# A change to a kernel

A Trainium2 kernel in Tile. Each change is traced through the code before it is run; then its result is given, and at the end why.

## The inputs

From the reference program:

~~~python
D_MODEL = 1024
BATCH = 1
SEQ = 2048
DEPTH = 1
DEC_BATCH = 8
DEC_SEQ = 1
PAST_LEN = 16384
PAGE_SIZE = 128
MIX_W = D_MODEL
GROUP_W = MIX_W // 2
RET_HEADS = 4
RET_DK = GROUP_W // RET_HEADS
RET_DV = GROUP_W // RET_HEADS
HG_HEADS = 4
HG_DK = GROUP_W // HG_HEADS
HG_DV = GROUP_W // HG_HEADS
N_IN_COLS = 8 * GROUP_W
CHUNK = 64
ROPE_BASE = 10000.0
NORM_EPS = 1e-6
kernel_name = "retention_hgrn2_parallel_heads_step"
_drawn_inputs = setup_inputs
def setup_inputs(seed: int = 0) -> dict:
    key = jax.random.key(seed)
    ks = jax.random.split(key, 12)
    f32 = jnp.float32
    return {
        "x_prompt": jax.random.normal(ks[0], (BATCH, SEQ, D_MODEL), f32),
        "x_sample": jax.random.normal(ks[1], (DEC_BATCH, DEC_SEQ, D_MODEL), f32),
        "state_ret": 0.3 * jax.random.normal(ks[2], (DEPTH, DEC_BATCH, RET_HEADS, RET_DK, RET_DV), f32),
        "state_hgrn": 0.3 * jax.random.normal(ks[3], (DEPTH, DEC_BATCH, HG_HEADS, HG_DK, HG_DV), f32),
        "norm_g": 1.0 + 0.01 * jax.random.normal(ks[4], (DEPTH, D_MODEL), f32),
        "w_in": jax.random.normal(ks[5], (DEPTH, D_MODEL, N_IN_COLS), f32) * D_MODEL ** -0.5,
        "ret_norm_g": 1.0 + 0.01 * jax.random.normal(ks[6], (DEPTH, GROUP_W), f32),
        "hg_norm_g": 1.0 + 0.01 * jax.random.normal(ks[7], (DEPTH, GROUP_W), f32),
        "hg_lb": 0.5 * jax.random.normal(ks[8], (DEPTH + 1, GROUP_W), f32),
        "w_out": jax.random.normal(ks[9], (DEPTH, 2 * GROUP_W, D_MODEL), f32) * (2 * GROUP_W) ** -0.5 * 0.5,
        "final_norm_g": 1.0 + 0.01 * jax.random.normal(ks[10], (D_MODEL,), f32),
    }
def setup_inputs(seed=0):
    import zlib
    import numpy as np
    out = dict(_drawn_inputs(seed))
    spreads = {}
    factors = {'norm_g': 11.37, 'ret_norm_g': 63.413, 'hg_norm_g': 62.221, 'final_norm_g': 33.311}
    for name, (base, spread) in spreads.items():
        noise = np.random.default_rng([zlib.crc32(name.encode()), seed]).standard_normal(out[name].shape)
        drawn = base * np.exp(spread * noise) if base else spread * noise
        out[name] = __import__('jax').numpy.asarray(drawn.astype(out[name].dtype))
    for name, factor in factors.items():
        out[name] = (out[name] * factor).astype(out[name].dtype)
    return out
~~~

## The kernel

This version passes the check below. Parts that the changes do not touch are left out, as marked.

~~~python
from contextlib import ExitStack
import numpy as np
import concourse.bass as bass
import concourse.tile as tile
from concourse import mybir
from concourse._compat import with_exitstack
from concourse.masks import make_identity
F32 = mybir.dt.float32
F32R = mybir.dt.float32r
U8 = mybir.dt.uint8
AF = mybir.ActivationFunctionType
ALU = mybir.AluOpType
PSUM = bass.MemoryType.PSUM
DRAM = bass.MemoryType.DRAM
P = 128
D = 1024
KT = D // P
T = 2048
# ... lines 19 to 21 left out
CH = HALF // P
GW = 512
# ... lines 24 to 29 left out
PACK_AT = {n: sum(list(PACK.values())[:i]) for i, n in enumerate(PACK)}
# ... lines 31 to 34 left out
def step_kernel(ctx, tc, a, out):
# ... lines 36 to 39 left out
    xp = ctx.enter_context(tc.tile_pool(name="xp", bufs=1))
    wp = ctx.enter_context(tc.tile_pool(name="wp", bufs=3))
    rawp = ctx.enter_context(tc.tile_pool(name="rawp", bufs=6))
    edge = ctx.enter_context(tc.tile_pool(name="edge", bufs=1, side="right"))
    edge.tile([P, 120], F32, name="edge")
    ps_pj = ctx.enter_context(tc.tile_pool(name="ps_pj", bufs=2, space=PSUM))
    ps_lv = ctx.enter_context(tc.tile_pool(name="ps_lv", bufs=2, space=PSUM))
    ps_o = ctx.enter_context(tc.tile_pool(name="ps_o", bufs=2, space=PSUM))
    ps_tr = ctx.enter_context(tc.tile_pool(name="ps_tr", bufs=2, space=PSUM))
# ... lines 49 to 60 left out
    w_sums_dram = [
        {op: dr.tile([P, 4, GW], F32, tag=f"ws{n}{op}", name=f"ws{n}{op}") for op in ("T1", "T2", "T3", "T4")}
# ... lines 63 to 92 left out
    const.tile([P, 120], F32, name="fill")
# ... lines 94 to 105 left out
    def behind(f):
        last = {}
        for i in reversed(nc.cur_bb.bb.instructions):
            if i.engine in (dve.engine, act.engine, sp.engine) and i.engine not in last:
                last[i.engine] = i
                if len(last) == 3:
                    break
        with ExitStack() as es:
            for i in last.values():
# ... lines 115 to 121 left out
    def w_load():
        if len(w_ready) < len(want):
            n, j = len(w_ready), want[len(w_ready)]
            if n >= 2 * NH:
                hl = tuple(wp.tile([P, D], F32R, tag="w" + t, name=f"w{n}_{t}") for t in "hl")
# ... lines 127 to 132 left out
            w_ready.append(split(r, f"w{n}_"))
            for t, x in zip(w_ready[-1], w_kept):
                w_stores.append((n, x[n], t))
    def w_next(j):
# ... lines 137 to 141 left out
        while w_stores and w_stores[0][0] <= n:
            _, dst, t = w_stores.pop(0)
# ... lines 144 to 147 left out
    def x_alloc(blk):
        pl = x0p[0] if blk % 2 else xp
        x_cur[blk] = tuple(pl.tile([P, KT, 528], F32R, tag=f"x{t}{1 - blk % 2}", name=f"x{t}{blk}") for t in "hl")
# ... lines 151 to 161 left out
    V_ORDER = [4, 5, 6, 7, 2, 3, 0, 1]
    TOK = V_ORDER + [1, 2, 4, 5, 3, 6, 7, 0] + list(range(8))
    N_V = len(V_ORDER)
    vctx = ExitStack()
    vq = vctx.enter_context(tc.tile_pool(name="vq", bufs=1))
    vt = vctx.enter_context(tc.tile_pool(name="vt", bufs=1))
    actx = ExitStack()
    abp = actx.enter_context(tc.tile_pool(name="abp", bufs=1, side="right"))
# ... lines 170 to 173 left out
    for n, op in enumerate(("B21", "B11")):
# ... lines 175 to 178 left out
    for op in ("T2", "T3", "T1", "B22", "T4"):
# ... lines 180 to 186 left out
    def bank(shape, name, at=None):
        if at is not None:
            return ((ps_pj, ps_lv)[at]).tile(shape, F32, tag=("pj", "lv")[at], name=name)
        pl, tag = ((ps_pj, "pj"), (ps_lv, "lv"), (ps_o, "o"), (ps_tr, "tr"))[(0, 1, 2, 0, 1, 2, 3)[bank_n[0] % 7]]
        bank_n[0] += 1
        return pl.tile(shape, F32, tag=tag, name=name)
    xr = {}
    def tok_load(i):
        p = TOK[i]
        xr[i] = [rawp.tile([P, 4, 2 * P], F32, tag="raw", name=f"xr{i}{j}") for j in range(2)]
        for j, r in enumerate(xr[i]):
            src = a_dram[p] if spooled(i) else a["x_t"][p]
            sp.dma_start(r, src[:, 4 * j : 4 * j + 4])
        if spooled(i):
            sraw[i] = [rawp.tile([P, 2, 4, P], F32, tag="raw", name=f"S{n}_{i}") for n in range(2)]
            for n, r in enumerate(sraw[i]):
                sp.dma_start(r, s_dram[p][n])
    def spooled(i):
        return i >= 2 * N_V or (i >= N_V and TOK[i] not in TOK[:2])
    def same(i):
        return 0 < i < len(TOK) and TOK[i] == TOK[i - 1]
    def slot(i):
        return (i - sum(same(n) for n in range(i + 1))) % 2
    def stats(i):
        p = V_ORDER[i]
        ms = sm.tile([P, 4], F32, tag="ms", name=f"ms{p}")
        for j in range(2):
            c = 2 * p + j
            for h in range(2):
                r = vq.tile([P, GW], F32, tag="xn", name=f"xn{c}{h}", bufs=2)
# ... lines 217 to 222 left out
    def spread_dg(i):
        t = vq.tile([P, GW], F32, tag="rk", name=f"dg{i}")
        dgs[i] = [t[:, :P], t[:, P : 2 * P]]
        for dg, c in zip(dgs[i], (2 * TOK[i], 2 * TOK[i] + 1)):
            dve.tensor_scalar(dg, ident, rs_all[:, c : c + 1], None, op0=ALU.mult)
    def spread(i):
        pt = ps_tr.tile([P, 2, P], F32, tag="tr", name=f"prs{i}")
        for j, dg in enumerate(dgs[i]):
            pe.matmul(pt[:, j], ones, dg, start=True, stop=True)
        dst = vq.tile([P, GW], F32, tag="rq", name=f"rb{i}")[:, :256]
# ... lines 233 to 235 left out
    def tok_ops(i):
        r0, r1 = xr[i]
        for j, r in enumerate((r0, r1)):
# ... lines 239 to 248 left out
            if not spooled(i):
                sp.dma_start(a_dram[TOK[i]][:, kk], r)
# ... lines 251 to 253 left out
        ta, tb = (rawp.tile([P, 2, 4, P], F32, tag="raw", name=f"S{n}_{i}") for n in range(2))
        s2, s3, s1, s4 = ta[:, 0], ta[:, 1], tb[:, 0], tb[:, 1]
        dve.tensor_tensor(s1, a21, a22, op=ALU.add)
        dve.tensor_tensor(s2, s1, a11, op=ALU.subtract)
# ... lines 258 to 260 left out
        for n, t in enumerate(sraw[i]):
            sp.dma_start(s_dram[TOK[i]][n], t)
    sraw = {}
    def s_split(i, m):
        hl = split(sraw[i][m].rearrange("p s k t -> p (s k t)"), f"s{i}{m}")
        for n, op in enumerate((("S2", "S3"), ("S1", "S4"))[m]):
            sop[i, op] = [
                x[:, n * 512 : n * 512 + 512].rearrange("p (k t) -> p k t", k=4) for x in hl
            ]
    def av(i, op, k):
        if op[0] == "S":
            return [t[:, k] for t in sop[i, op]]
        if op == "A21":
            return [t[:, k] for t in a21[i]]
        return [t[:, 3 * slot(i) + ("A11", "A12", "A22").index(op), k] for t in ablk]
    def v_out(n, c, ty, src):
        half, cc = divmod(c, CH)
        sp.dma_start(vg_dram[n][half][ty][cc], src)
    PRODUCTS = [("A11", "B11"), ("A12", "B21"), ("S2", "T2"), ("S3", "T3"), ("S1", "T1"), ("S4", "B22"), ("A22", "T4")]
    def three(ps, x, w, first, last, more=False):
        for n, (xx, ww) in enumerate(((x[0], w[0]), (x[0], w[1]), (x[1], w[0]))):
            pe.matmul(
                ps, xx, ww, start=(first and n == 0), stop=(last and n == 2), skip_group_check=more
# ... lines 284 to 289 stand in the diff
        t1, t2 = (vq.tile([P, GW], F32, tag="xn", name=f"t{n}{name}", bufs=2) for n in range(2))
        u = t2.rearrange("p (h two d) -> p h two d", two=2, d=64)
        nh = GW // P
        c, sn = (
            cs[:, 64 * n : 64 * n + 64].unsqueeze(1).to_broadcast([cs.shape[0], (2 - n) * nh, 64]) for n in range(2)
        )
        np_ = cs.shape[0]
        dve.tensor_tensor(
            t1[:np_].rearrange("p (h d) -> p h d", d=64), src.rearrange("p (h d) -> p h d", d=64), c, op=ALU.mult
        )
        dve.tensor_tensor(u[:np_, :, 1], x[:, :, 0], sn, op=ALU.mult)
        dve.scalar_tensor_tensor(u[:np_, :, 0], x[:, :, 1], -1.0, sn, op0=ALU.mult, op1=ALU.mult)
        dve.tensor_tensor(dst, t1[:np_], t2[:np_], op=ALU.add)
    def rot_load(i):
        rot[i] = vq.tile([P, 2, P], F32, tag="rot", name=f"rot{i}")
        sp.dma_start(rot[i], a["rot"][TOK[i]])
    rot = {}
    def v_pair(i, after):
        n_set = i // N_V
# ... lines 309 to 315 stand in the diff
            if key:
                pl, tag = (abp, "zh0") if c % 2 else (vq, "rk")
                o = pl.tile([P, GW], F32, tag=tag, name=f"rk{c}")
                rk[c] = o
            else:
                o = vq.tile([P, GW], F32, tag="vo", name=f"vo{i}{c}{ty}", bufs=3)
            src = o if plus else ps
            if plus == "p5":
                act.activation(o, ps, AF.Copy)
                dve.tensor_tensor(o, o, box[plus], op=ALU.add)
            elif plus:
                dve.tensor_tensor(o, ps, box[plus], op=ALU.add)
            elif not n_set:
                act.activation(o, ps, AF.Copy)
            if n_set and ty:
                sg = box[plus] if plus else o
                act.activation(sg, src, AF.Sigmoid)
                dve.tensor_tensor(o, src, sg, op=ALU.mult)
            elif n_set:
                turn(o, src, rot[i][:, c - ca], f"{i}{c}")
            if n_set == 1 and ty == 0:
# ... lines 337 to 343 stand in the diff
            ps = banks[b]
            for k in range(4):
                three(ps, av(i, x, k), wv(w, k), first and k == 0, k == 3, not first)
                if k == 1:
                    for f in after.get(n - 0.5, ()):
                        f()
            if n == 0:
                keep("s1", ps)
            elif n == 1:
# ... lines 353 to 358 stand in the diff
                emit(ca + 1, 1, ps, "p5")
            elif n == 5:
                emit(ca, 1, ps, "u2")
            else:
                emit(ca + 1, 0, ps, None)
            for f in after.get(n, ()):
                f()
    q_wait = []
    def q_flip():
        c, o = q_wait.pop(0)
        pt = ps_tr.tile([P, 4, P], F32, tag="tr", name=f"pqt{c}")
        for h in range(NH):
            pe.transpose(pt[:, h], o[:, h * P : (h + 1) * P], ident)
        t = vq.tile([P, GW], F32, tag="vo", name=f"qt{c}", bufs=3)
        act.activation(t, pt.rearrange("p a b -> p (a b)"), AF.Copy)
        sp.dma_start(qt_dram[c], t)
    x0r = {}
    def tok_load0(i, k0):
        tag = {0: "s1", 4: "u2", 2: "rv", 6: "vo"}[k0]
        r = vq.tile([P, GW], F32, tag=tag, name=f"x0r{i}{k0}", bufs=3 if tag == "vo" else 1)
        x0r[i, k0] = r.rearrange("p (k t) -> p k t", k=2)
        sp.dma_start(x0r[i, k0], a["x_t"][V_ORDER[i], :, k0 : k0 + 2])
    def x_split0(i, k):
# ... lines 382 to 392 left out
    def wv_load(k, cuts=1):
        pl, tag = {3: (wp, "wh"), 7: (wp, "wl")}.get(k, (rawp, "raw"))
        wr[k] = pl.tile([P, 2, GW], F32, tag=tag, name=f"wvr{k}")
# ... lines 396 to 405 left out
    def w_sums(r0, r1):
# ... lines 407 to 410 left out
        return ("T2", r1[:, 1]), ("T3", r0[:, 1]), ("T1", r0[:, 0]), ("T4", r1[:, 0])
# ... lines 412 to 428 left out
    def wg_decode_out(n):
        t, u = (vq.tile([NB, GW], F32, tag="vo", name=f"gd{n}{ty}", bufs=3) for ty in range(2))
        for ty, x in enumerate((t, u)):
# ... lines 432 to 434 left out
        sg = vq.tile([NB, GW], F32, tag="rg", name=f"gds{n}")
# ... lines 436 to 439 left out
        r = vq.tile([NB, GW], F32, tag="rv", name=f"gdr{n}")
        rotd = vq.tile([NB, GW], F32, tag="rk", name=f"rotd{n}")[:, :P]
# ... lines 442 to 466 left out
    def wg_split(op):
        h, l = Bop[op]
        for n, r in enumerate(wg_raw[op]):
            kk = slice(2 * n, 2 * n + 2)
            hi_lo(h[:, kk], l[:, kk], r)
    def decode_inputs():
        msd = sm.tile([NB, 2], F32, tag="msd", name="msd")
        for h in range(2):
            r = vq.tile([NB, GW], F32, tag="xn", name=f"xns{h}", bufs=2)
# ... lines 476 to 480 left out
    def four(ps, x, w, first, last):
        for j in range(4):
            pe.matmul(ps[32 * j : 32 * j + x.shape[1]], x, w[:, j * 256 : j * 256 + 256], start=first, stop=last)
# ... lines 484 to 488 left out
    def decode_values_out():
        for ty in range(2):
            t = vq.tile([NB, GW], F32, tag="vo", name=f"vd{ty}", bufs=3)
# ... lines 492 to 508 left out
    def plain_out(i, c, ty, ps):
        cc = 2 * V_ORDER[i] + c
        o = vq.tile([P, GW], F32, tag="vo", name=f"vp{cc}{ty}", bufs=3)
        act.activation(o, ps, AF.Copy, scale=rs_all[:, cc : cc + 1])
        v_out(0, cc, ty, o)
    def plain_k(i, ps, c, ty, k, first, last):
        three(ps, av(i, f"A{c + 1}{k // 4 + 1}", k % 4), wv(f"B{k // 4 + 1}{ty + 1}", k % 4), first, last)
# ... lines 516 to 583 left out
    lm = vq.tile([P, GW], F32, tag="rv", name="lm")[:, : len(SMALL) * 16]
# ... lines 585 to 593 left out
    def r_load(c, x):
        rb_of[c, x] = vq.tile([P, GW], F32, tag="r" + x, name=f"r{x}{c}")
        src = qt_dram[c] if x == "q" else vg_dram["vg".index(x)][c // CH]["vg".index(x)][c % CH]
        sp.dma_start(rb_of[c, x], src)
    def r_flip(c):
        pt = ps_tr.tile([P, 4, P], F32, tag="tr", name=f"pkt{c}")
        for h, cc in enumerate(heads):
            pe.transpose(pt[:, h], rk[c][:, cc], ident)
        act.activation(zz["kT"], pt.rearrange("p a b -> p (a b)"), AF.Copy)
        for h, cc in enumerate(heads):
            act.activation(rk[c][:, cc], rk[c][:, cc], AF.Copy, scale=gkd[:, h : h + 1])
    def r_score(c):
        pa = ps_o.tile([P, 4, P], F32, tag="o", name=f"par{c}")
        for h, cc in enumerate(heads):
            pe.matmul(pa[:, h], zz["kT"][:, cc], rb_of[c, "q"][:, cc], start=True, stop=True)
        for h, cc in enumerate(heads):
            dve.scalar_tensor_tensor(zz["rA"][:, cc], pa[:, h], gk[:, h : h + 1], causal, op0=ALU.mult, op1=ALU.mult)
    def r_update(c):
        pu = ps_o.tile([P, 4, P], F32, tag="o", name=f"pur{c}")
        for h, cc in enumerate(heads):
            pe.matmul(pu[:, h], rk[c][:, cc], rb_of[c, "v"][:, cc], start=True, stop=True)
        rb_of[c, "u"] = pu
    def r_out(c):
        po = ps_o.tile([P, 4, P], F32, tag="o", name=f"por{c}")
        for h, cc in enumerate(heads):
            pe.matmul(po[:, h], zz["rA"][:, cc], rb_of[c, "v"][:, cc], start=True, stop=c == 0)
            if c:
                pe.matmul(po[:, h], rb_of[c, "q"][:, cc], zz["rS"][:, cc], start=False, stop=True)
        pu = rb_of[c, "u"]
        for h, cc in enumerate(heads):
            if c:
                dve.scalar_tensor_tensor(zz["rS"][:, cc], zz["rS"][:, cc], GAMMA[h] ** P, pu[:, h], op0=ALU.mult, op1=ALU.add)
            else:
                dve.tensor_copy(zz["rS"][:, cc], pu[:, h])
        o = vq.tile([P, GW], F32, tag="vo", name=f"obr{c}", bufs=3)
        ms = sm.tile([P, 4], F32, tag="oms", name=f"omr{c}")
        for h, cc in enumerate(heads):
            act.activation(o[:, cc], po[:, h], AF.Square, scale=P ** -0.5, accum_out=ms[:, h : h + 1])
        pool.tensor_tensor(ms, ms, epsg, op=ALU.add)
        pool.tensor_tensor(ms, ms, mhalf[:, :4], op=ALU.pow)
        for h, cc in enumerate(heads):
            dve.scalar_tensor_tensor(
                o[:, cc], po[:, h], ms[:, h : h + 1], rb_of[c, "g"][:, cc], op0=ALU.mult, op1=ALU.mult
            )
        rb_of[c, "o"] = o
    def r_turn(c):
        o = rb_of[c, "o"]
        pt = ps_tr.tile([P, 4, P], F32, tag="tr", name=f"potr{c}")
        for h, cc in enumerate(heads):
            pe.transpose(pt[:, h], o[:, cc], ident)
        for h, cc in enumerate(heads):
            act.activation(o[:, cc], pt[:, h], AF.Copy, scale=ng[:, h : h + 1])
        pool.dma_start(
            o_dram[:NH, :, c * P : (c + 1) * P].rearrange("h d t -> d h t"), o.rearrange("p (h t) -> p h t", t=P)
        )
    def r_last():
        sf = vq.tile([P, GW], F32, tag="vo", name="sf", bufs=3)
        for h, cc in enumerate(heads):
            dve.tensor_scalar(sf[:, cc], zz["rS"][:, cc], 1.0 / GAMMA[h], None, op0=ALU.mult)
        pool.dma_start(
            out["new_ret_prompt"][0, 0].rearrange("h d v -> d h v"), sf.rearrange("p (h v) -> p h v", v=P)
        )
    def r_steps(p):
        ca, cb = 2 * p, 2 * p - 1
        cb = min(cb, 2 * N_V - 1)
# ... lines 659 to 665 stand in the diff
            put(1, lambda: r_flip(cb))
# ... lines 667 to 672 stand in the diff
            put(3, lambda: r_load(ca, "q"), lambda: r_load(ca, "v"))
            d = 0 if p else 0.5
            put(3.5 + d, lambda: r_flip(ca))
            put(4 + d, lambda: r_load(ca, "g"))
            put(4.5 + d, lambda: r_score(ca), lambda: r_update(ca))
            if p:
                put(5.5, lambda: r_out(ca), lambda: r_load(ca + 1, "q"), lambda: r_load(ca + 1, "v"))
        return at
    dec = {}
    def d_load(hd):
        ty, h = divmod(hd, NH)
        S = rawp.tile([P, NB, P], F32, tag="raw", name=f"dS{hd}")
        vb = rawp.tile([P, NB, P], F32, tag="raw", name=f"dv{hd}")
        sp.dma_start(S, (a["state_ret"], a["state_hgrn"])[ty][0, :, h].rearrange("b d v -> d b v"))
        sp.dma_start(vb, vd_dram[ty, :, h * P : (h + 1) * P].partition_broadcast(P))
        dec["l", hd] = (S, vb)
    def d_mul(hd, n):
        ty, h = divmod(hd, NH)
        S, vb = dec["l", hd]
        if n == 0:
            kd = dk[:, hd].unsqueeze(2).to_broadcast([P, NB, P])
            dve.tensor_tensor(vb, vb, kd, op=ALU.mult)
        elif ty == 1:
# ... lines 696 to 712 left out
    def d_mm(hd):
# ... lines 714 to 719 left out
        else:
            e = vq.tile([P, GW], F32, tag="xn", name=f"de{hd}", bufs=2)
# ... lines 722 to 726 left out
    n_tok = len(TOK)
    SPLIT_AT = 3
    for i in range(2, n_tok):
        after = {n: [] for n in range(7)}
        m, j = i // N_V + 1, i % N_V
        if N_V <= i < 2 * N_V:
            after[3.5 if i > N_V + 1 else 4.5 if i > N_V else 5.5] = [q_flip]
        if N_V < i <= 2 * N_V:
            after.setdefault(2.5 if i < N_V + 3 else 1.5 if i < 2 * N_V else 2, []).append(q_flip)
        if i in (N_V, 2 * N_V):
            after[4 if i == N_V else 1] += [lambda m=i // N_V: wg_decode_turn(m)]
        if i == 2 * N_V:
            r_begin()
        if i >= 2 * N_V:
            for n, f in r_steps(i - 2 * N_V).items():
                after.setdefault(n, []).extend(f)
        if same(i + 1):
            for op in ("S1", "S2", "S3", "S4"):
                sop[i + 1, op] = sop[i, op]
        elif i + 1 < n_tok:
# ... lines 747 to 749 left out
            tied = behind if i >= N_V - 1 else lambda f: f()
# ... lines 751 to 755 left out
        if i + 2 < n_tok and not same(i + 2):
            at = 5 if i % N_V > 2 else 2
# ... lines 758 to 760 left out
        if i + 2 < N_V:
            after[0] += [lambda i=i: stats(i + 2)]
        if N_V <= i + 1 < n_tok:
# ... lines 764 to 767 left out
        if m < 3:
# ... lines 769 to 771 left out
            if j == 7:
                after[0] += [lambda m=m: wg_decode_out(m)]
                for n, (_, op, _) in enumerate(CHAIN):
                    after[n] = [lambda m=m, op=op: wg_fetch(m, op)] + after[n]
        if i >= N_V - 1 and j in (7, 0) and i < n_tok - 1:
            for n, (_, op, _) in enumerate(CHAIN):
                if (n + SPLIT_AT) // 7 == (j + 1) % N_V:
                    after[3 if n == 6 else (n + SPLIT_AT) % 7] += [lambda op=op: behind(lambda: wg_split(op))]
        if i == 2 * N_V + 2:
            after[0] += [lambda: d_pad(0)]
        hd = i - 2 * N_V - 2
        if 0 <= hd < NH:
            after[3] += [lambda hd=hd: d_load(hd)]
            after[4] += [lambda hd=hd: behind(lambda: d_mul(hd, 0))]
            after[6] += [lambda hd=hd: behind(lambda: d_add(hd))]
        if 0 < hd <= NH:
            after[1] += [lambda hd=hd: d_mm(hd - 1)]
        if i == n_tok - 1:
            after[0] += [w_load]
            after[0] += [lambda: x_alloc(0), lambda: x_raw.update({(0, kp): x_load(0, kp) for kp in range(4)})]
            for kp in range(4):
                after[2 + kp] += [lambda kp=kp: behind(lambda: x_split(0, kp, x_raw[0, kp]))]
            after[4] += [w_load]
        v_pair(i, after)
    ectx = ExitStack()
    rctx = ExitStack()
    pools = {}
    def scan_pools():
        vctx.close()
        pools["ep"] = ectx.enter_context(tc.tile_pool(name="ep", bufs=1, side="right"))
        pools["vp"] = ctx.enter_context(tc.tile_pool(name="vp", bufs=12))
        pools["tp"] = ctx.enter_context(tc.tile_pool(name="tp", bufs=4))
        up = pools["up"] = rctx.enter_context(tc.tile_pool(name="up", bufs=1))
# ... lines 805 to 811 stand in the diff
    }
    def seg_steps(w, half, seg, name, evac):
        t0, n, blk, b0 = seg
# ... lines 815 to 822 stand in the diff
            ps = box["ps"]
            for k in range(part * 2, part * 2 + 2):
                kk = slice(k * P, (k + 1) * P)
                for i, (ww, x) in enumerate(((wh, xh), (wh, xl), (wl, xh))):
                    pe.matmul(
                        ps, ww[:, kk], x[:, k, b0 : b0 + n],
                        start=(k == 0 and i == 0), stop=(k == KT - 1 and i == 2),
                    )
        return [(n / 400, lambda p=p: step(p)) for p in range(4)] + [(0, lambda: evac(t0, n, box["ps"]))]
    def w_load_ahead():
        while len(w_ready) < min(w_used[0] + AHEAD, len(want)):
            w_load()
    def sub_steps(half, j, name, evac, seg_list=None):
        box = []
        def w():
            if not box:
                box.append(w_next(j))
            return box[0]
        return [seg_steps(w, half, seg, name, evac) for seg in SEGS[half]]
    def values(n, half, ty, h, g):
        v = pools["vp"].tile([P, 4, P], F32, tag="v", name=f"v{n}{half}{ty}{h}{g}")
        sp.dma_start(v, vg_dram[n][half][ty][4 * g : 4 * g + 4, :, h * P : (h + 1) * P].rearrange("c t d -> t c d"))
        return v
    def hgrn_proj(half, h):
        name = f"h{half}{h}"
# ... lines 848 to 854 stand in the diff
            return u
        def evac_f(t0, n, ps):
            f, k = alloc()["f"], u["k"]
            tt = slice(t0, t0 + n)
            xr = pools["tp"].tile([P, 512], F32, tag="tmp", name=f"fx{name}{t0}")
            sg = pools["tp"].tile([P, 512], F32, tag="tmp", name=f"fs{name}{t0}")
            act.activation(sg[:, :n], ps, AF.Sigmoid)
            act.activation(xr[:, :n], ps, AF.Sigmoid, scale=-1.0)
            act.activation(f[:, tt], sg[:, :n], AF.Identity, scale=lb1[:, h : h + 1], bias=lb[:, h : h + 1])
            act.activation(k[:, tt], xr[:, :n], AF.Copy, scale=lb1[:, h : h + 1])
        def evac_q(t0, n, ps):
            f, q, qt = (alloc()[x] for x in ("f", "q", "qt"))
            tt = slice(t0, t0 + n)
            sg = pools["tp"].tile([P, 512], F32, tag="tmp", name=f"qs{name}{t0}")
            act.activation(sg[:, :n], ps, AF.Sigmoid)
            dve.tensor_tensor(q[:, tt], ps, sg[:, :n], op=ALU.mult)
            m = min(t0 + n, HALF)
            dve.tensor_tensor(qt[:, t0:m], q[:, t0:m], f[:, t0:m], op=ALU.mult)
        steps = [
            sub_steps(half, HF * NH + h, "f" + name, evac_f),
            sub_steps(half, HQ * NH + h, "q" + name, evac_q),
        ]
        return u, steps
    def tail_steps(half, hd, acol, qcol, vcol, kT, decay, box, eps, gcol, name, ksb, ns):
# ... lines 879 to 890 left out
        def uu(g):
            st = st_tile()
            pu = ps_lv.tile([P, 4, P], F32, tag="lv", name=f"pu{name}{g}")
# ... lines 894 to 932 left out
        return dict(k0=lambda: kt(0), k1=lambda: kt(1), u0=lambda: uu(0), u1=lambda: uu(1),
                    o0=lambda: oo(0), o1=lambda: oo(1), t0=lambda: tr(0), t1=lambda: tr(1))
# ... lines 935 to 945 left out
    def hgrn_rec(half, h, u):
# ... lines 947 to 950 left out
        box = {}
        vcol, gcol = (lambda c, n=n: box[n, c // 4][:, c % 4] for n in "vg")
        def load():
# ... lines 954 to 965 left out
        def products():
            box["fp"] = pools["ep"].tile([P, HALF], F32, tag="fp", name=f"fp{name}")
            for li in range(len(LEVELS)):
                two = spans(li).rearrange("p (n two) -> p n two", two=2)
                dve.tensor_tensor(spans(li + 1), two[:, :, 0], two[:, :, 1], op=ALU.mult)
            box["dec"] = sm.tile([P, CH], F32, tag="dec", name=f"dec{name}")
            dve.tensor_copy(box["dec"], spans(len(LEVELS)))
# ... lines 973 to 983 left out
        def keep(li):
            b = LEVELS[li]
            ss = pools["ep"].tile([P, 3 * 512], F32, tag="kept", name=f"kept{name}{li}")
            act.activation(ss[:, 512:], k[:, :HALF], AF.Copy)
            act.activation(
                ss[:, :512].rearrange("p (n b) -> p n b", b=b), views(b)[0][:, :, 1, :], AF.Copy
            )
            box["kept"] = ss
            update(li)
# ... lines 993 to 998 left out
                    if ss is None:
                        kk = k[:, at : at + 32]
                        n0 = (c * 4 + i) * m
                        qq = views(b)[0][:, n0 : n0 + m, 1, :]
                    else:
                        kk = ss[:, 512 + at : 512 + at + 32]
                        qq = ss[:, at // 2 : at // 2 + 16]
                    pe.matmul(dst[32 * i : 32 * i + 32, c], kk, qq, start=True, stop=True)
        def put(src, li):
            b = LEVELS[li]
            m = 32 // (2 * b)
            mk = lmask[:, li * 16 : (li + 1) * 16].rearrange("p (n b) -> p n b", b=b)
            dve.copy_predicated(
                box["Ab"].rearrange("p c (n two b) -> p c n two b", two=2, b=b)[:, :, :, 1, :],
                mk.unsqueeze(1).to_broadcast([P, CH, m, b]),
                src,
            )
        def scores0():
            box["Ab"] = pools["up"].tile([P, CH, 32], F32, tag="Ab", name=f"Ab{name}")
            pa = ps_lv.tile([P, CH, 2, 32], F32, tag="lv", name=f"pa{name}")
            for c in range(CH):
                for i in range(4):
# ... lines 1021 to 1027 stand in the diff
            put(pa[:, :, 1].rearrange("p c (n two b) -> p c n two b", two=2, b=1)[:, :, :, 1, :], 0)
            keep(1)
        def level(li, n):
            b = LEVELS[li + n]
            if n == 0:
                box["pl"] = ps_lv.tile([P, 2, CH, 16], F32, tag="lv", name=f"pl{name}{li}")
                small(box["pl"][:, 0], li, box["kept"])
            else:
                small(box["pl"][:, 1], li + 1)
                update(li + 1)
            put(box["pl"][:, n].rearrange("p c (n b) -> p c n b", b=b), li + n)
            if n:
                keep(li + 2)
        def scores3():
            p5 = ps_lv.tile([P, CH, 32], F32, tag="lv", name=f"pl{name}5")
            p6 = ps_lv.tile([64, CH, 64], F32, tag="lv", name=f"pl{name}6")
            ss = box["kept"]
            for c in range(CH):
                for i in range(2):
                    at = c * P + 64 * i
                    pe.matmul(
                        p5[64 * i : 64 * i + 32, c], ss[:, 512 + at : 512 + at + 32],
                        ss[:, at // 2 : at // 2 + 32], start=True, stop=True,
                    )
            for c in range(CH):
                pe.matmul(
                    p6[:, c], k[:, c * P : c * P + 64], qt[:, c * P + 64 : (c + 1) * P],
                    start=True, stop=True,
                )
            update(6)
            for i in (0, 64):
                act.activation(A[i : i + 32, :, i + 32 : i + 64], p5[i : i + 32], AF.Copy)
            act.activation(A[0:64, :, 64:128], p6, AF.Copy)
            for i in range(4):
                pp = slice(32 * i, 32 * i + 32)
                act.activation(A[pp, :, pp], box["Ab"][pp], AF.Copy)
        t = tail_steps(
            half, hd, lambda c: A[:, c], lambda c: qt[:, c * P : (c + 1) * P], vcol, k,
            lambda c: box["dec"][:, c : c + 1], box, EPS, gcol, name, {}, CH,
        )
        def begin():
            box["old"] = keep_state(half, hd, name)
# ... lines 1070 to 1076 stand in the diff
                (0.6, t["t0"]), (0.73, t["t1"]), (0.73, last)]
        if half == 0:
            levels.insert(0, (0.0, lambda: collect(h, u)))
        return levels, rest
    def collect(h, u):
        for dst, key in ((dq, "q"), (dk, "k"), (df, "f")):
            dve.tensor_copy(dst[:, NH + h], u[key][:, HALF:])
    t_dram = {
        (x, n): dr.tile([P, 2, 4, GW], F32, tag=f"t{x}{n}", name=f"t_dram{x}{n}") for x in "hl" for n in range(2)
    }
    traw = {}
    def t_load_raw(k):
        traw[k] = [rawp.tile([P, 2, GW], F32, tag="raw", name=f"wot{k}{n}") for n in range(3)]
        for n in range(2):
            sp.dma_start(
                traw[k][n].rearrange("p a b -> p (a b)"), a["w_out"][(k + 4 * n) * P : (k + 4 * n + 1) * P, :]
            )
    def t_sum(k, n):
        ra, rb, t = traw[k]
        if n == 0:
            dve.tensor_tensor(t[:, 1], rb[:, 1], ra[:, 1], op=ALU.subtract)
        elif n == 1:
            dve.tensor_tensor(ra[:, 1], ra[:, 1], ra[:, 0], op=ALU.subtract)
        elif n == 2:
# ... lines 1101 to 1134 left out
        before = next(i for i in reversed(nc.cur_bb.bb.instructions) if i.engine == sp.engine)
# ... lines 1136 to 1139 left out
            wd["ps"] = ps_tr.tile([P, 256], F32, tag="tr", name="pyd")
# ... lines 1141 to 1157 left out
    for hd, at in zip(range(NH, 2 * NH), (4.4, 5.1, 5.9, 6.6)):
# ... lines 1159 to 1161 left out
    for k, at in enumerate((0.15, 0.5, 1.75, 2.45)):
# ... lines 1163 to 1169 left out
    def place(steps, extra):
        out_, extra = [], list(extra)
        for n, s in enumerate(steps):
            while extra and extra[0][0] <= n / len(steps):
                out_.append((0, extra.pop(0)[1]))
            out_.append(s)
        return out_ + [(0, s) for _, s in extra]
    def merge(fill, *recs):
        rec = sorted((t for r in recs for t in r), key=lambda t: t[0])
        total = sum(w for w, _ in fill)
        at, n = 0.0, 0
        for w, s in fill:
# ... lines 1182 to 1186 left out
        for _, s in rec[n:]:
            s()
    def weave(steps, extra, lo=0.0, hi=1.0):
        out_, n = [], 0
        for i, s in enumerate(steps):
# ... lines 1192 to 1196 left out
    def unit(i):
        half, h = order[i]
        u, subs = hgrn_proj(half, h)
        steps = []
        if i in SEG_MAJOR:
            for n in range(len(SEGS[half])):
                group = []
                for sub in subs:
                    group += sub[n]
                if (i, n) in sides:
                    group = weave(group, sides[i, n](), 0.0, 1.0 if i != 3 or n == 1 else 0.6)
                steps += group
        else:
            for sub in subs:
                for g in sub:
                    steps += g
        return steps, u
    SEG_MAJOR = (0, 3, 4, 7)
    def x_steps(blk):
# ... lines 1216 to 1218 left out
        def load(kp):
            raw[kp] = x_load(blk, kp)
        def part(kp):
            behind(lambda: x_split(blk, kp, raw[kp]))
            if kp + 1 < 4:
                load(kp + 1)
        return [lambda: (x_alloc(blk), load(0))] + [lambda kp=kp: part(kp) for kp in range(4)]
    wo = []
    def wo_steps(i):
        def alloc():
            pl = x0p[0] if i else xp
            wo.append(tuple(pl.tile([P, 4, D], F32R, tag=f"x{t}{1 - i}", name=f"wo{t}{i}") for t in "hl"))
        def part(j):
            oh, ol = wo[i]
            k = 4 * i + j
            r = rawp.tile([P, D], F32, tag="raw", name=f"wor{k}")
            sp.dma_start(r, a["w_out"][k * P : (k + 1) * P, :])
            act.activation(oh[:, j], r, AF.Copy)
            dve.tensor_tensor(ol[:, j], r, oh[:, j].bitcast(F32), op=ALU.subtract)
        return [alloc] + [lambda j=j: part(j) for j in range(4)]
    x2 = x_steps(2)
    sides = {
        (0, 0): lambda: x_steps(1),
        (3, 1): lambda: x2[:3],
        (3, 2): lambda: x2[3:],
        (4, 0): lambda: x_steps(3),
        (7, 1): lambda: wo_steps(0),
    }
    levels, rest, late = [], [], []
# ... lines 1248 to 1268 stand in the diff
            x0p.append(ctx.enter_context(tc.tile_pool(name="x0p", bufs=1, side="right")))
            x_alloc(1)
            scan_pools()
        merge(fill, levels, late)
        late = rest
        levels, rest = hgrn_rec(*order[i], u)
    fg = pools["tp"].tile([P, D], F32, tag="fg", name="fg", bufs=1)
    sp.dma_start(fg, a["final_norm_g"].partition_broadcast(P))
    Top = {}
    t1, t2 = [], []
    def topv(op, k):
        if op in ("T1", "T2"):
            return [t[k] for t in (t1 if op == "T1" else t2)]
        return [t[:, k] for t in Top[op]]
    def t_load(n, pair):
        for x, t in zip("hl", Top[n]):
            sp.dma_start(t.bitcast(F32), t_dram[x, pair[0]][:, pair[1]])
    def t2_load():
        for x in "hl":
            t2.append([pools["vp"].tile([P, GW], F32R, tag="v", name=f"oT2{x}{n}") for n in range(4)])
            for n in range(4):
                sp.dma_start(t2[-1][n].bitcast(F32), t_dram[x, 0][:, 0, n])
# ... lines 1291 to 1309 left out
    def o_load(c):
        r = rawp.tile([P, 8, P], F32, tag="raw", name=f"or{c}")
        sp.dma_start(r, o_dram[:, :, c * P : (c + 1) * P].rearrange("h p t -> p h t"))
        oc[c] = split(r.rearrange("p h t -> p (h t)"), f"oc{c}_")
    def out_steps(c):
        box = {}
        def part(kh, i, s):
            if (kh, i, s) == pairs[0] + (0,):
# ... lines 1318 to 1321 left out
                box["ps"] = [
                    ps_pj.tile([P, 512], F32, tag="pj", name=f"py{c}{n}") for n in range(2)
# ... lines 1324 to 1327 left out
            for k in range(4 * kh + 2 * s, 4 * kh + 2 * s + 2):
                kk = slice(k * P, (k + 1) * P)
                for n, (o, w) in enumerate(((oh, wh), (oh, wl), (ol, wh))):
# ... lines 1331 to 1358 left out
    def op_s12(i):
        a11, a12, a21, a22 = op_views(i)
        ta, tb = (rawp.tile([P, 2, 4, P], F32, tag="raw", name=f"oS{n}_{i}") for n in range(2))
# ... lines 1362 to 1369 left out
    def op_pair(i, src, n0, n1, pl=None):
        src = src.rearrange("p a b -> p (a b)") if len(src.shape) == 3 else src.rearrange("p s a b -> p (s a b)")
        if pl is None:
            h, l = split(src, f"op{i}{n0}")
        else:
            h, l = (pl.tile([P, D], F32R, tag="q" + t, name=f"op{i}{n0}{t}", bufs=2) for t in "hl")
            hi_lo(h, l, src)
        for n, o in enumerate((n0, n1)):
            oop[i, o] = [x[:, n * GW : (n + 1) * GW] for x in (h, l)]
    def op_a(i):
        op_pair(i, oraw[i][0], "A11", "A12")
    def op_s23(i):
        op_pair(i, osum[i][0], "S2", "S3")
    def op_s14(i):
        op_pair(i, osum[i][1], "S1", "S4", op)
    def op_a22(i):
        h, l = (pools["tp"].tile([P, GW], F32R, tag=t, name=f"op{i}A22{t}", bufs=2) for t in ("ks", "ob"))
        hi_lo(h, l, op_views(i)[3].rearrange("p a b -> p (a b)"))
        oop[i, "A22"] = (h, l)
# ... lines 1389 to 1396 left out
    def y_out(c, ms, last):
# ... lines 1398 to 1400 left out
        cols = [slice(0, 512), slice(512, D)] if last else [slice(0, D)]
        for n, cc in enumerate(cols):
# ... lines 1403 to 1405 left out
            ((sp, act)[n] if last else pool).dma_start(out["y_prompt"][0, rows, cc], xro[c][:, cc])
    def o_pair(i, after):
        ca, cb = 2 * i, 2 * i + 1
        last = cb == T // P - 1
        box = {}
        lo, hi = slice(0, GW), slice(GW, D)
        ms = {c: sm.tile([P, 2], F32, tag="yms", name=f"yms{c}") for c in (ca, cb)}
        def keep(key):
            box[key] = pools["tp"].tile([P, GW], F32, tag="tmp", name=f"o{key}_{i}")
            return box[key]
        for step, n in enumerate((0, 1, 2, 4, 5, 3, 6) if last else (0, 1, 2, 4, 5, 6, 3)):
# ... lines 1417 to 1421 left out
            xa, xb = xro[ca], xro[cb]
            if n == 0:
                act.activation(keep("s1"), ps, AF.Copy)
                dve.tensor_tensor(xa[:, lo], xa[:, lo], box["s1"], op=ALU.add)
            elif n == 1:
                dve.tensor_tensor(xa[:, lo], ps, xa[:, lo], op=ALU.add)
                y_sq(ca, lo, ms[ca][:, 0:1])
            elif n == 2:
                dve.tensor_tensor(keep("u2"), ps, box["s1"], op=ALU.add)
            elif n == 4:
                dve.tensor_tensor(keep("u4"), ps, box["u2"], op=ALU.add)
                dve.tensor_tensor(xa[:, hi], xa[:, hi], box["u4"], op=ALU.add)
                dve.tensor_tensor(xb[:, hi], xb[:, hi], box["u4"], op=ALU.add)
            elif n == 5:
                dve.tensor_tensor(xa[:, hi], ps, xa[:, hi], op=ALU.add)
                y_sq(ca, hi, ms[ca][:, 1:2])
                y_out(ca, ms[ca], False)
                dve.tensor_tensor(xb[:, lo], xb[:, lo], box["u2"], op=ALU.add)
            elif n == 3:
                dve.tensor_tensor(xb[:, hi], ps, xb[:, hi], op=ALU.add)
                dve.tensor_tensor(xb[:, lo], ps, xb[:, lo], op=ALU.add)
                y_sq(cb, hi, ms[cb][:, 0:1])
                if not last:
                    y_sq(cb, lo, ms[cb][:, 1:2])
                    y_out(cb, ms[cb], last)
            else:
                dve.tensor_tensor(xb[:, lo], xb[:, lo], ps, op=ALU.subtract)
                if last:
                    y_sq(cb, lo, ms[cb][:, 1:2])
                    y_out(cb, ms[cb], last)
# ... lines 1452 to 1458 left out
    Top["T4"] = [w[:, :, GW:] for w in wo[0]]
    Top["B11"] = [w[:, :, :GW] for w in wo[0]]
    Top["B21"] = [w[:, :, :GW] for w in wo[1]]
    Top["B22"] = [w[:, :, GW:] for w in wo[1]]
    fill = []
    for c in range(PLAIN):
        fill += out_steps(c)
    fill = place(fill, sorted([
        *((0.02 + 0.04 * n, s) for n, s in enumerate(wo1[1:])),
        (0.2, d_norm), (0.6, t2_load), (0.65, lambda: op_load(p0)), (0.75, lambda: op_s12(p0)),
        (0.8, lambda: op_s34(p0)), (0.85, lambda: op_a(p0)), (0.9, lambda: op_s23(p0)),
        (0.95, lambda: t_load("T4", (1, 0))),
    ], key=lambda t: t[0]))
    merge(fill, [(0.57 * at, f) for at, f in levels], [(0.57 * at, f) for at, f in late], [(0.55 + 0.5 * at, f) for at, f in rest])
# ... lines 1473 to 1475 left out
    for x in "hl":
        t1.append([
            pools["vp"].tile([P, GW], F32R, tag="v", name=f"oT1{x}{n}") if x == "h"
            else oe.tile([P, GW], F32R, tag=f"T1{x}{n}", name=f"oT1{x}{n}") for n in range(4)
# ... lines 1480 to 1483 left out
    Top["T3"] = [op.tile([P, 4, GW], F32R, tag="T3" + t, name="oT3" + t) for t in "hl"]
    xr_load(p0)
    op_s14(p0)
    t_load("T3", (0, 1))
# ... lines 1488 to 1499 left out
        after = {}
# ... lines 1501 to 1522 left out
def _layout(x_prompt, x_sample, state_ret, state_hgrn, norm_g, w_in, ret_norm_g, hg_norm_g,
# ... lines 1524 to 1570 left out
    arrays["pack"] = c(np.concatenate([arrays.pop(n).reshape(P, -1) for n in PACK], 1))
# ... lines 1572 to 1590 left out
~~~

## The check

Each version is built for the chip and then run in the instruction-level simulator with its race detector on. The run must end, and the outputs must be finite and agree with the reference within bounds. A version can fail by a data race, a semaphore race, a deadlock, NaN or inf, wrong values, a read of memory that it has not written, or a refusal by the build. The simulator fills memory that was never written with NaN and refuses most reads of bytes that still belong to an earlier tile. Tile gives a tile its slot at its first write; tiles of one tag take their slots in the order in which the code first writes them, while other ready work may be reordered; a deadlock over slots is found when the kernel is built.

## Change 1, to the kernel above

~~~diff
--- before.py
+++ after.py
@@ -284,6 +284,8 @@
             )
     CHAIN = [("A11", "B11", "a"), ("A12", "B21", "b"), ("S2", "T2", "a"), ("S1", "T1", "c"),
              ("S3", "T3", "a"), ("S4", "B22", "c"), ("A22", "T4", "a")]
+    CHAIN_LAST = [("A11", "B11", "a"), ("A12", "B21", "b"), ("S2", "T2", "a"), ("A22", "T4", "d"),
+                  ("S3", "T3", "a"), ("S1", "T1", "c"), ("S4", "B22", "c")]
     def turn(dst, src, cs, name):
         x = src.rearrange("p (h two d) -> p h two d", two=2, d=64)
         y = dst.rearrange("p (h two d) -> p h two d", two=2, d=64)
@@ -309,7 +311,7 @@
         ca = 2 * TOK[i]
         box, banks = {}, {}
         def keep(tag, ps):
-            box[tag] = vq.tile([P, GW], F32, tag="u2" if tag == "u2" else "s1", name=f"{tag}_{i}")
+            box[tag] = vq.tile([P, GW], F32, tag="s1" if tag in ("s1", "p5") else "u2", name=f"{tag}_{i}")
             act.activation(box[tag], ps, AF.Copy)
         def emit(c, ty, ps, plus):
             key = n_set == 2 and ty == 0
@@ -337,7 +339,8 @@
                 q_wait.append((c, o))
             elif not key:
                 v_out(n_set, c, ty, o)
-        for n, (x, w, b) in enumerate(CHAIN):
+        last = i == len(TOK) - 1
+        for n, (x, w, b) in enumerate(CHAIN_LAST if last else CHAIN):
             first = b not in banks
             if first:
                 banks[b] = bank([P, GW], f"pv{i}{b}", None if n_set < 2 else 0 if b == "a" else 1)
@@ -353,6 +356,14 @@
                 emit(ca, 0, ps, "s1")
             elif n == 2:
                 keep("u2", ps)
+            elif last:
+                if n == 4:
+                    keep("u3", ps)
+                    emit(ca + 1, 0, banks["d"], "u3")
+                elif n == 5:
+                    emit(ca + 1, 1, ps, "u3")
+                elif n == 6:
+                    emit(ca, 1, ps, "u2")
             elif n == 3:
                 keep("p5", ps)
             elif n == 4:
@@ -659,7 +670,12 @@
         at = {}
         def put(n, *f):
             at.setdefault(n, []).extend(f)
-        if p:
+        if p == N_V:
+            put(0, lambda: r_load(cb, "g"))
+            put(1, lambda: r_score(cb), lambda: r_update(cb))
+            put(2, lambda: r_out(cb))
+            put(5, lambda: r_turn(cb))
+        elif p:
             if p == 1:
                 put(0, lambda: r_out(0), lambda: r_load(1, "q"), lambda: r_load(1, "v"))
             put(0, lambda: r_load(cb, "g"))
@@ -667,6 +683,8 @@
             put(2, lambda: r_score(cb), lambda: r_update(cb))
             put(3, lambda: r_out(cb))
             put(5, lambda: r_turn(cb))
+        if p == N_V - 1:
+            put(6, lambda: r_flip(ca + 1))
         if p:
             put(0.5 if p > 1 else 1.5, lambda: r_turn(ca - 2))
         if p < N_V:
@@ -805,7 +823,6 @@
         pools["A"] = up.tile([P, CH, P], F32, tag="Ah", name="Ah")
         dve.memset(pools["A"], 0.0)
         pools["S"] = [up.tile([P, P], F32, tag=f"S{u}", name=f"S{u}") for u in range(NH)]
-    HEADED = "fh01"
     SEGS = {
         0: [(0, 512, 0, 0), (512, 256, 1, 0), (768, 264, 1, 256)],
         1: [(0, 512, 2, 0), (512, 512, 3, 0)],
@@ -815,8 +832,7 @@
         box = {}
         def step(part):
             if part == 0:
-                pl, tag = (ps_lv, "lv") if name == HEADED and t0 == 0 else (ps_pj, "pj")
-                box["ps"] = pl.tile([P, n], F32, tag=tag, name=f"pj{name}_{t0}")
+                box["ps"] = ps_pj.tile([P, n], F32, tag="pj", name=f"pj{name}_{t0}")
                 w_load_ahead()
             wh, wl = w()
             xh, xl = x_cur[blk]
@@ -848,7 +864,7 @@
         u = {}
         def alloc():
             if not u:
-                for x, b in (("f", 1), ("k", 2)):
+                for x, b in (("f", 2), ("k", 2)):
                     u[x] = pools["ep"].tile([P, HALF + NB], F32, tag=f"u{x}", name=f"{x}{name}", bufs=b)
                 u["qq"] = pools["ep"].tile([P, 2, HALF + NB], F32, tag="uqq", name=f"qq{name}", bufs=2)
                 u["q"], u["qt"] = u["qq"][:, 0], u["qq"][:, 1, :HALF]
@@ -1021,7 +1037,6 @@
                     cc = slice(c * P + 32 * i, c * P + 32 * i + 32)
                     pe.matmul(pa[32 * i : 32 * i + 32, c], k[:, cc], u["qq"][:, :, cc], start=True, stop=True)
             update(0)
-            products()
             dve.tensor_tensor(
                 box["Ab"], pa[:, :, 0], id32.unsqueeze(1).to_broadcast([P, CH, 32]), op=ALU.mult
             )
@@ -1070,7 +1085,7 @@
         def last():
             if half == 1:
                 pool.dma_start(out["new_hgrn_prompt"][0, 0, h], pools["S"][hd - NH])
-        levels = [(0.1, scores0), (0.25, lambda: level(1, 0)), (0.39, lambda: level(1, 1)), (0.4, load),
+        levels = [(0.0, products), (0.07, scores0), (0.25, lambda: level(1, 0)), (0.39, lambda: level(1, 1)), (0.4, load),
                   (0.55, lambda: level(3, 0)), (0.68, lambda: level(3, 1)), (0.84, scores3),
                   (0.95, t["k0"]), (0.98, t["k1"])]
         rest = [(0.02, begin), (0.13, t["u0"]), (0.28, t["u1"]), (0.43, t["o0"]), (0.47, t["o1"]),
@@ -1248,21 +1263,16 @@
     tail = r_steps(N_V)
     tail_f = [lambda n=n: [f() for f in tail[n]] for n in sorted(tail)]
     for i in range(len(order)):
-        fill, u = next_unit if i == 1 else unit(i)
-        if i == 1:
-            fill.insert(4, fill.pop(0))
+        fill, u = unit(i)
         fill = place(fill, [(at, lambda f=f: behind(f)) for at, f in side_steps(i)])
         if i == 0:
             head = [n for n, (w, f) in enumerate(fill) if w][:8]
             early = [fill[n][1] for n in head]
             fill = [x for n, x in enumerate(fill) if n not in head]
-            next_unit = unit(1)
-            early += [f for w, f in next_unit[0][:4]]
-            del next_unit[0][:4]
             x_raw.update({(1, kp): x_load(1, kp) for kp in range(4)})
             for n, f in enumerate(early):
                 f()
-                if n in (0, 1, 4, 6, 8, 11):
+                if n in (0, 1, 2, 4, 7):
                     tail_f.pop(0)()
             r_last()
             actx.close()
~~~

### Trace

1. Hunks in order.
   - CHAIN_LAST adds a second product order with a new bank key "d".
   - `keep` picks tag "s1" for s1 and p5, and "u2" for every other name.
   - `v_pair` selects CHAIN_LAST when `i == len(TOK) - 1` and gains a `last` branch for n = 4, 5, 6.
   - `r_steps` gains a p == 8 branch, and a `r_flip(ca + 1)` at key 6 for p == 7.
   - HEADED is removed, so every projection accumulator comes from ps_pj.
   - Tag "uf" goes from 1 to 2 buffers.
   - `products()` leaves `scores0` and becomes its own entry at 0.0.
   - The preissue of unit 1 is removed, and the tail pops move to n in (0, 1, 2, 4, 7).

2. Algebra of the last pair. TOK has 24 entries, so `last` is i = 23 with n_set = 2. TOK[23] = 7, so ca = 14.
   - Bank a holds A11B11, then + S2T2 (u2), then + S3T3 (u3).
   - In the old chain, bank a at n = 6 is u3 + A22T4 and is emitted as (ca+1, 0). The new n = 4 emits `banks["d"]` + u3, the same sum.
   - Old n = 4 emits u3 + S1T1 as (ca+1, 1). New n = 5 emits bank c (S1T1) + u3, the same.
   - Old n = 5 emits S1T1 + S4B22 + u2. New n = 6 does the same, with c accumulated.
   The sums agree, so wrong values do not arise from the formula.

3. PSUM banks of i = 23. `None if n_set < 2 else 0 if b == "a" else 1` puts a in ps_pj and b, d, c in ps_lv, which has two buffers. b is read by emit at n = 1, and d by emit at n = 4. c is third and takes b's slot. Its first write is at n = 5, after b's last read at n = 1. Each has its own bank and `first` is true for each, so the start flags are right. Nothing waits in a circle at this level.

4. SBUF slots of the kept tiles. The pool is `vq = ...tile_pool(name="vq", bufs=1)`, and `keep` passes no bufs, so tag "u2" has one slot. At i = 23:
   - n = 0 writes s1 (tag s1), read at n = 1.
   - n = 2 writes u2 (tag u2).
   - n = 4 `keep("u3", ps)` calls `"s1" if tag in ("s1", "p5") else "u2"`. The name u3 is in neither, so its tag is "u2".
   - n = 6 `emit(ca, 1, ps, "u2")` still reads box["u2"] in `dve.tensor_tensor(o, ps, box[plus], op=ALU.add)`, then writes it with the Sigmoid and reads it once more.
   Two tiles therefore want the single slot while the first has uses left. Question: can the scheduler run the n = 6 uses before u3's first write?

5. Following the edges. u3's first write is the ScalarE copy at n = 4, which needs u2 released. The release waits on every accessor of u2, so on the n = 6 add, Sigmoid and multiply. The n = 6 add reads bank c after the four S4·B22 steps. Those matmuls accumulate (`first` false) into the tile that the n = 5 emit reads: `emit(ca + 1, 1, ps, "u3")` with ps = bank c. That read must see S1T1 alone, so the n = 6 matmuls wait for it as a write after a read. The same instruction's other input is box["u3"], which needs u3's first write. The chain closes: u3 write → u2 release → n = 6 add → n = 6 matmuls → n = 5 add → u3 write. No reordering of ready work breaks it, since every link is a data or slot dependence.

6. Did the old order have this? Old p5 took tag s1 at n = 3, after s1's last read at n = 1, and among the kept tiles of a pair u2 was alone in its tag. The new order for i < 23 still keeps only s1, u2 and p5 with the same tags. The circle exists only at i = 23, but that iteration is always traced.

7. `r_steps` at p = 7: ca = 14, cb = 13.
   - r_flip(13) is at 1 and r_update(13) at 2, both reading rk[13]. rk[15] takes abp tag "zh0" at n = 4, behind those reads.
   - Key 6 is r_flip(15), with rk[15] emitted at n = 4. It overwrites zz["kT"], whose reader r_score(14) runs at 4.5, earlier in the code.
   - r_flip also scales rk[15] by gkd after its transposes, and r_update(15) comes in the tail.
   This part is consistent.

8. Tail at p = 8: cb = min(15, 15) = 15. The keys are 0, 0.5, 1, 2 and 5, with 0.5 for r_turn(14). That is five, and the pops at 0, 1, 2, 4, 7 are five within the eight early steps. q and v of chunk 15 were loaded at 5.5 of p = 7. r_score(15) finds kT from key 6. r_last follows r_out(15). The count matches.

9. The g source: r_load(14, "g") reads `vg_dram[1][..][1]`, written by n_set = 1. The last pair's gate goes to vg_dram[2] through `v_out(n_set, ...)`, so moving its emit to n = 6 changes nothing for that read.

10. HEADED and next_unit. With unit 1 no longer preissued, "fh01" at t0 = 0 uses ps_pj in its ordinary place. No printed line still names HEADED or next_unit. `x_raw.update` for block 1 remains.

11. "uf" with two buffers adds (1024 + NB) × 4 bytes, about 4 KiB per partition with NB = 8 (DEC_BATCH). The pool total rests on left-out lines and cannot be formed. `products` at 0.0 precedes scores0 at 0.07 and fills box["fp"] and box["dec"] before update(0). The bodies of update and spans are left out, so whether update(0) alters what products reads is not visible.

12. Weighing. The one-slot circle on vq tag "u2" at i = 23 holds on every schedule and shows when slots are assigned during the build. The remaining doubt is the space for "uf", only possible, and update's unseen body. The forecast is a deadlock over slots: u3 waits for the slot of u2, whose last uses sit behind a matmul that waits on a read of u3.

Verdict before the run: it deadlocks (chance of passing: 4 in 100).

### Result

The version deadlocked.

~~~text
DeadlockException: Deadlock detected!
Tile rq15_5431 (needed by I-5432, InstDMACopy from kernel.py::608) is waiting for a slot of tag 'rq' of pool 'vq' (bufs=1); all of that tag's slots are held by rq14_5308.
Tile rv15_5433 (needed by I-5434, InstDMACopy from kernel.py::608) is waiting for a slot of tag 'rv' of pool 'vq' (bufs=1); all of that tag's slots are held by rv14_5310.
Tile rg15_5481 (needed by I-5482, InstDMACopy from kernel.py::608) is waiting for a slot of tag 'rg' of pool 'vq' (bufs=1); all of that tag's slots are held by rg14_5346.
Tile u3_23_5336 (needed by I-5337, InstActivation from kernel.py::315) is waiting for a slot of tag 'u2' of pool 'vq' (bufs=1); all of that tag's slots are held by u2_23_5252.
If the tiles on a line above must be live at the same time, raise bufs= for their tag or give some of them another tag.
  line 1596, in kernel: with tile.TileContext(nc) as tc, tc.manual_schedule(engines={mybir.EngineType.PE}):
~~~

## Trying a fix

Steps 4 and 5 found this fault. The last line of the message is their circle: u3_23 wants the one 'u2' slot that u2_23 holds. The rq15, rv15 and rg15 lines follow, since r_out(14) at 5.5 sits behind the blocked n = 6 matmuls. Tag "s1" is free after n = 1.

~~~diff
--- before.py
+++ after.py
@@ -312,5 +312,5 @@
         box, banks = {}, {}
         def keep(tag, ps):
-            box[tag] = vq.tile([P, GW], F32, tag="s1" if tag in ("s1", "p5") else "u2", name=f"{tag}_{i}")
+            box[tag] = vq.tile([P, GW], F32, tag="s1" if tag in ("s1", "p5", "u3") else "u2", name=f"{tag}_{i}")
             act.activation(box[tag], ps, AF.Copy)
         def emit(c, ty, ps, plus):
~~~

u3 now waits only for s1 of i = 23, whose last read is the n = 1 add, so it can be written at n = 4 while u2 lives on to n = 6. No p5 exists in that iteration, and no space is added in vq. The remaining risk was hidden behind the build failure: products running before update(0), which rests on left-out lines. Chance of passing: 82 in 100.

The patched version passed the check.

The run confirms the cause: the build finishes, the check passes, and the waits on the chunk 14 tiles go with the circle. The patched version was not run on a chip. The patch cures the fault and keeps every part of the change. It gives up only a separate slot from s1: u3 must follow the last read of s1 at n = 1, which comes earlier in the chain anyway. The pair's line is the message's fourth tile line; "line 1596" comes after it. The second "uf" buffer and the earlier `products` passed with it, and neither was tested alone.

## Why change 1 failed

The deciding rule is that a slot stays taken until the last access of its tile; it comes from `bufs=1` on `vq` and from the message. Before the change the kept tiles besides u2 went to "s1": p5 followed the last read of s1, and among the kept tiles of a pair u2 was alone in its tag.

On a chip. The build stops while the instructions are being ordered, so no program exists and nothing reaches a chip.

On a chip. The build stops while the instructions are being ordered, so no program exists and nothing reaches a chip.

The trace in hindsight. The forecast was right. Steps 4 and 5 decided it, and they hold. The trace did not foresee the three waits on the chunk 14 tiles, which are consequences. Step 11 left open the space of "uf" and what `update` does to the input of `products`. The patched version keeps both edits, so those doubts, the five tail pops of step 8 and the removal of HEADED in step 10 are settled as far as this check goes.

To carry over. When a reordered product chain adds a kept tile, find the tag that its name maps to in the helper. If all slots of that tag are taken when the new tile is first written, check that no remaining use of the tile whose slot it must get waits, by data, by another slot or by queue order, on the new tile. Here such a use waited through accumulating matmuls on a read that needed the new tile.
